# A change to a kernel

A Trainium2 kernel in raw Bass. Each change is traced through the code before it is run; then its result is given, and at the end why.

## The inputs

From the reference program:

~~~python
D_MODEL = 1024
BATCH = 1
SEQ = 256
DEPTH = 1
DEC_BATCH = 8
DEC_SEQ = 4
PAST_LEN = 2048
PAGE_SIZE = 128
N_META = 16
D_HG = D_MODEL // 2
HG_HEADS = 4
HG_DK = D_HG // HG_HEADS
HG_DV = D_HG // HG_HEADS
HG_CHUNK = 16
D_SSM = D_MODEL - D_HG
SSM_GROUP = 16
SSM_GROUPS = D_SSM // SSM_GROUP
SSM_STATE = 64
D_IN = 4 * D_HG + D_SSM
PEER_HEADS = 8
PEER_NKEYS = 128
PEER_EXPERTS = PEER_NKEYS * PEER_NKEYS
PEER_TOPK = 16
PEER_DHALF = 128
PEER_BLOCK = 256
DN_ALPHA = (2.0 * DEPTH) ** 0.25
DN_BETA = (8.0 * DEPTH) ** -0.25
LN_EPS = 1e-5
RMS_EPS = 1e-6
kernel_name = 'hymba_hgrn2_s5_peer_step'
F32 = jnp.float32
~~~

The reference program's inputs, by name, type and shape:

~~~text
x_prompt: float32 [1, 256, 1024]
x_sample: float32 [8, 4, 1024]
state_hgrn: float32 [1, 8, 4, 128, 128]
state_ssm_re: float32 [1, 8, 32, 64]
state_ssm_im: float32 [1, 8, 32, 64]
meta_tokens: float32 [16, 1024]
ln_emb_g: float32 [1024]
ln_emb_b: float32 [1024]
lb_logits: float32 [2, 512]
w_in: float32 [1, 1024, 2560]
b_in: float32 [1, 2560]
hg_norm_g: float32 [1, 512]
ssm_a_re: float32 [1, 32, 64]
ssm_a_im: float32 [1, 32, 64]
ssm_log_dt: float32 [1, 32]
ssm_b_re: float32 [1, 32, 64, 16]
ssm_b_im: float32 [1, 32, 64, 16]
ssm_c_re: float32 [1, 32, 16, 64]
ssm_c_im: float32 [1, 32, 16, 64]
ssm_d: float32 [1, 512]
w_glu: float32 [1, 512, 512]
b_glu: float32 [1, 512]
w_out: float32 [1, 1024, 1024]
ln1_g: float32 [1, 1024]
ln1_b: float32 [1, 1024]
peer_w_q: float32 [1, 1024, 2048]
peer_keys: float32 [1, 8, 2, 128, 128]
peer_u: float32 [1, 16384, 1024]
peer_v: float32 [1, 16384, 1024]
ln2_g: float32 [1, 1024]
ln2_b: float32 [1, 1024]
~~~

## The kernel

This version passes the check below. Parts that the changes do not touch are left out, as marked.

~~~python
from contextlib import ExitStack
import concourse.bass as bass
from concourse import mybir
from concourse.alu_op_type import AluOpType as ALU
ACT = mybir.ActivationFunctionType
F32 = mybir.dt.float32
F32R = mybir.dt.float32r
U8 = mybir.dt.uint8
U32 = mybir.dt.uint32
AX = mybir.AxisListType.X
P = 128
D = 1024
DC = D // P
META, SEQ, NB, NS = 16, 256, 8, 4
NPROMPT = META + SEQ
NSAMP = NB * NS
NT = NPROMPT + NSAMP
TILES = [(0, 128), (128, 128), (256, 48)]
T2P = 16
T2_ROWS = 48
HEADS = 4
DHG = 512
NPAIR = 16
SC = 4
NCH = NT // SC
NCP = NPROMPT // SC
PH = 8
NK = 128
TOPK = 16
NP = NT - META
PTILES = [(0, 128), (128, 128), (256, 32)]
ND = SEQ
NG = 32
QB = 2 * PH
U_ROUND = QB // 4
V_ROUND = U_ROUND + NK // 4
ROUNDS = V_ROUND + NK // 4
V_HALF = 8 * V_ROUND
EXP_ROUND = U_ROUND + 12
G_FIRST = 56
GROUPS = ND // 4
G_ROUND = U_ROUND + G_FIRST // 4
SUM_AT = 104
TAIL = NK - 4
V_ROWS = (QB + NK) * NK
ALPHA = 2.0 ** 0.25
LN_EPS = 1e-5
RMS_EPS = 1e-6
LOWEST = -3.4028234663852886e38
PI_IN = 3.1415925
TWO_PI_HI = 6.28125
TWO_PI_MID = 0.0019350051879882812
TWO_PI_LO = 3.019916050561733e-07
ROUND = 12582912.0
COLS = {}
# ... lines 56 to 58 left out
NCOLS = sum(n for _, n in COLS.values())
def trunk(nc, x_prompt, x_sample, meta, state, cols_in, s5bc, rows_in, masks_in, consts_in,
# ... lines 61 to 63 left out
    with ctx:
        ARENA = 16512
        def at(name, first, shape, dt=F32):
            return nc.alloc_sbuf_tensor_at(name, shape, dt, offset=ARENA + 4 * first)
        def sem(name):
            return ctx.enter_context(nc.semaphore(name))
        bank = [ctx.enter_context(nc.psum_tensor(f"bank{i}", [P, 512], F32)) for i in range(8)]
# ... lines 71 to 107 left out
        iota = at("iota", 40064, [P, P])
# ... lines 109 to 125 left out
        cm_scan = at("cm_scan", 24160, [P, 2, NPAIR, NCP])
        gate_sig = [at(f"gate_sig{t}", first, [P, DHG]) for t, first in enumerate((35552, 36064, 45208))]
        store = at("store", 0, [P, NK, ND])
        xw = at("xw", 40192, [P, 2, DC, NP], F32R)
        raw = at("raw", 44800, [P, 4, D])
        parts = at("parts", 48896, [P, 4, 2, D // 2], F32R)
        scores_s = at("scores_s", 28256, [P, 4, NK])
        idx_f = at("idx_f", 28768, [P, 2, 3, P])
        assert G_FIRST * ND <= 24160
        tk_sc = at("tk_sc", 29536, [P, 2 * PH + 2, TOPK])
        tk_sum = at("tk_sum", 29824, [P, 2 * PH + 2])
        tk_val = at("tk_val", 29856, [P, 4, TOPK])
        tk_idx = at("tk_idx", 29920, [P, 4, TOPK], U32)
        tk_idxf = at("tk_idxf", 29984, [P, 4, TOPK])
        tk_ci = at("tk_ci", 30048, [P, 2, TOPK], U32)
        tk_ab = at("tk_ab", 30080, [P, 2, 2, TOPK], U32)
        tk_abf = at("tk_abf", 30144, [P, 2, 2, TOPK])
        tk_cand = at("tk_cand", 30208, [P, 2, TOPK, TOPK])
        tk_eq = at("tk_eq", 30720, [P, 2, 2, TOPK, TOPK])
        key_s = at("key_s", 31744, [P, 2, NG])
        row_f = at("row_f", 31808, [P, 2, NG])
        sel_s = at("sel_s", 32768, [P, NG])
        row_u = at("row_u", 32800, [P, 2, NG], U32)
        g_s = at("gate_s", 32864, [P, NG])
        a_s = at("a_s", 32896, [P, NG])
        c_s = at("c_s", 32928, [P, NG])
        idx_t = at("idx_t", 32960, [P, 3, ND])
        hot1 = at("hot1", 33728, [P, 2, 4, P])
        hot_g = at("hot_g", 34752, [P, 2, 4, P])
        w_hi = at("w_hi", 33728, [P, 2, ND], F32R)
        w_lo = at("w_lo", 34752, [P, 2, ND], F32R)
        x_s = at("x_samples", 35840, [P, D])
        u_got = [at(f"u_got{k}", 36864 + 1024 * k, [P, D]) for k in range(3)]
        v_got = [at(f"v_got{k}", 36864 + 1024 * k, [P, D]) for k in range(3)] + [at("v_got3", 43264, [P, D])]
        x_res = at("x_res", 40192, [P, 2, D])
        acc_s = at("acc_s", 42240, [P, D])
        iota_ps = bank[4][:, 384:512]
        rows_ln2 = at("rows_ln2", 0, [P, 2, D])
        tail_parts = at("tail_parts", 4096, [P, 4, 2, D // 2], F32R)
        tail_w = at("tail_w", 8192, [P, 2, 2, ND], F32R)
        def v_parts(b, half, a):
            if TAIL <= b < TAIL + 2:
                return tail_parts[:, 2 * (b - TAIL) + half, a, :]
            return parts[:, 2 * (b % 2) + half, a, :]
        def v_weights(b, a):
            if TAIL <= b < TAIL + 2:
                return tail_w[:, b - TAIL, a, :]
            return (w_hi, w_lo)[a][:, b % 2, :]
        taken = [0]
        def vec(n):
            taken[0] += n
            assert taken[0] <= 440
            return small[:, taken[0] - n:taken[0]]
        def col(name):
            a, n = COLS[name]
            return cols[:, a:a + n]
        s5v = [vec(16) for _ in range(22)]
        stats = vec(36)
# ... lines 184 to 187 left out
        JOBS = [("xT", t, i) for t in range(3) for i in range(2)]
# ... lines 189 to 192 left out
        LEVELS = [0, 1, 2, 4, 8, 16, 32, 64]
        def level_tiles(h):
            return [0, 1, 2] if h <= 8 else [0, 1]
        def tiles_before(h):
            return sum(len(level_tiles(k)) for k in LEVELS if 0 < k < h)
        BETWEEN = {h: job for h, job in zip(LEVELS, [("gate", t) for t in range(2)] + [("y", b) for b in range(3)])}
# ... lines 199 to 209 left out
        MIX_ORDER = [2, 0, 1]
# ... lines 211 to 221 left out
        J = {name: n for n, name in enumerate(JOBS)}
# ... lines 223 to 225 left out
        def bank_of(*name):
            return bank[J[name] % 8]
        def computed(eng, *name):
            if name[0] == "Q":
                eng.wait_ge(parts_used, 4 + 2 * (name[1] + 1))
            else:
                eng.wait_ge(ps_full, sum(other[0] != "Q" for other in JOBS[:J[name] + 1]))
        def readout(ins, *name):
            ins.then_inc(ps_read[J[name] % 8], 1)
        def evacuated(eng, *name):
            eng.wait_ge(ps_read[J[name] % 8], J[name] // 8 + 1)
        def x1_parts(t, i, a):
            t0, n = TILES[t]
            m = max(META - t0, 0)
            return (bank_of("x1T", t, i)[:, 0:4 * n].rearrange("p (c n) -> p c n", n=n)[:, :, m:n],
                    xw[:, a, 4 * i:4 * i + 4, t0 + m - META:t0 + n - META])
# ... lines 242 to 286 left out
        ms_ready = sem("ms_ready")
        rms_ready = sem("rms_ready")
        og_ready = sem("og_ready")
        glu_s = sem("glu_s")
        x1_ready = sem("x1_ready")
        xw_ready = sem("xw_ready")
        tk_neg = sem("tk_neg")
        tk_exp = sem("tk_exp")
        idx_ready = sem("idx_ready")
        hi_ready = sem("hi_ready")
        lo_ready = sem("lo_ready")
        parts_used = sem("parts_used")
        gelu_done = sem("gelu_done")
        idxT_full = sem("idxT_full")
        idxT_ready = sem("idxT_ready")
        hots_ready = sem("hots_ready")
        hot_used = sem("hot_used")
        applied = sem("applied")
        copied = sem("copied")
        gelu_bank = sem("gelu_bank")
        u_read = sem("u_read")
        whi_ready = sem("whi_ready")
        wlo_ready = sem("wlo_ready")
        res_back = sem("res_back")
        res_moved = sem("res_moved")
        sel_ready = sem("sel_ready")
        rows_known = sem("rows_known")
        u_row = [sem(f"u_row{k}") for k in range(3)]
        v_row = [sem(f"v_row{k}") for k in range(4)]
        dotted = sem("dotted")
        act_s = sem("act_s")
        c_ready = sem("c_ready")
        v_added = sem("v_added")
        ys_full = sem("ys_full")
        yj_read = sem("yj_read")
        rows2_sem = sem("rows2_sem")
        centred = sem("centred")
        scaled = sem("scaled")
        y_out_ready = sem("y_out_ready")
        y_last_ready = sem("y_last_ready")
        y_sample_ready = sem("y_sample_ready")
        y_full = sem("y_full")
        def chain(eng, s):
            count = [0]
            def link(ins):
                count[0] += 1
                ins.then_inc(s, 1)
                eng.wait_ge(s, count[0])
            return link
        def cmul(eng, link, out, x, a, tmp):
            eng.tensor_tensor(tmp[0], x[0], a[0], ALU.mult)
            eng.tensor_tensor(tmp[1], x[1], a[1], ALU.mult)
            eng.tensor_tensor(tmp[2], x[0], a[1], ALU.mult)
            link(eng.tensor_tensor(tmp[3], x[1], a[0], ALU.mult))
            eng.tensor_tensor(out[0], tmp[0], tmp[1], ALU.subtract)
            link(eng.tensor_tensor(out[1], tmp[2], tmp[3], ALU.add))
        def cmul_conj(eng, link, out, x, a, tmp):
            eng.tensor_tensor(tmp[0], x[0], a[0], ALU.mult)
            eng.tensor_tensor(tmp[1], x[1], a[1], ALU.mult)
            eng.tensor_tensor(tmp[2], x[1], a[0], ALU.mult)
            link(eng.tensor_tensor(tmp[3], x[0], a[1], ALU.mult))
            eng.tensor_tensor(out[0], tmp[0], tmp[1], ALU.add)
            link(eng.tensor_tensor(out[1], tmp[2], tmp[3], ALU.subtract))
        def wide(v, n):
            return v.unsqueeze(2).broadcast_to([P, NPAIR, n])
        masks = mask_words[:, :].bitcast(U8)
        def mask(h, t):
            k = [0, 1, 2, 4, 8, 16].index(h)
            if t < 2:
                m, w, n = masks[:, k * 128:(k + 1) * 128], 128, 128
            else:
                m, w, n = masks[:48, 768 + k * 48:768 + (k + 1) * 48], 48, 48
            return m.unsqueeze(1).broadcast_to([n, HEADS, w])
        w_groups = [(w_in, 2048), (w_in, 512), (w_in, 0), (w_in, 1024), (w_in, 1536),
                    (w_out, 0), (w_out, 512)]
        W_LAST = [("u", 3), ("f", 3), ("q", 3), ("gate", 2), ("gate", 1)]
        W_GROUP = {"u": 0, "f": 1, "q": 2, "v": 3, "gate": 4}
# ... lines 364 to 366 left out
        def side(x, h, t, which):
            t0, n = TILES[t]
            v = x[:, :, t0:t0 + n]
            return v if h == 1 else v.rearrange("p h (b s k) -> p h b s k", s=2, k=h)[:, :, :, which, :]
        def later(x, h, t):
            return side(x, h, t, 1)
        def earlier(x, h, t):
            return side(x, h, t, 0)
# ... lines 375 to 390 left out
        def _(sp):
# ... lines 392 to 396 left out
            def load_w(n):
                if n >= 2:
                    computed(sp, *W_LAST[n - 2])
                w, c0 = w_groups[n]
                sp.dma_start(w_ring[:, n % 2, :, :],
                             w[:, c0:c0 + 512].rearrange("(c p) e -> p c e", p=P)).then_inc(w_loaded[n % 2], 16)
# ... lines 403 to 460 left out
            for g in range(4):
                sp.dma_start(x_s[NG * g:NG * g + NG, :], x_tok[T2P:48, 2, :]).then_inc(res_moved, 16)
            def load_blocks(i, slots=range(4)):
                for s in slots:
                    sp.wait_ge(lo_ready, 8 * i + 2 * (s + 1))
                    sp.dma_start(raw[:, (s + 2) % 4, :], blocks[bass.ds(4 * i + (s + 4), 1)].squeeze(0)
                                 ).then_inc(uv_landed[s], 16)
# ... lines 468 to 478 left out
            sp.wait_ge(y_sample_ready, 1)
            sp.dma_start(y_sample, x_s[0:NG, :]).then_inc(out_sem, 16)
            sp.wait_ge(y_out_ready, 1)
            sp.dma_start(y_prompt[0:P, :], x_res[:, 0, :]).then_inc(out_sem, 16)
# ... lines 483 to 488 left out
        def _(pe):
            def begin(*name):
                n = J[name]
                if n >= 8:
                    pe.wait_ge(ps_read[n % 8], n // 8)
                return bank[n % 8]
            mm = nc.tensor.matmul
            def transposes(name, srcs):
                b = begin(*name)
                for k, (src, n) in enumerate(srcs):
                    last = nc.tensor.transpose(b[:, k * n:(k + 1) * n], src, ident[:n, :n])
                last.then_inc(ps_full, 1)
            def x_transposes(kind, t, halves=(0, 1)):
                t0, n = TILES[t]
                for i in halves:
                    transposes((kind, t, i), [(x_tok[:n, t, (4 * i + c) * P:(4 * i + c + 1) * P], n)
                                              for c in range(4)])
# ... lines 506 to 509 left out
            def weights(n):
                pe.wait_ge(w_loaded[n % 2], 16 * (n // 2 + 1))
                return w_ring[:, n % 2, :, :]
            def project(kind):
                w = weights(W_GROUP[kind])
                for m in range(4):
                    b = begin(kind, m)
                    for c in range(DC):
                        last = mm(b[:, 0:NT], w[:, c, m * P:(m + 1) * P], x_t[:, c, :],
                                  start=c == 0, stop=c == DC - 1)
                    last.then_inc(ps_full, 1)
            def project_tok(kind, t):
                w = weights(W_GROUP[kind])
                t0, n = TILES[t]
                b = begin(kind, t)
                for c in range(DC):
                    last = mm(b[:n, :], x_t[:, c, t0:t0 + n], w[:, c, :], start=c == 0, stop=c == DC - 1)
                last.then_inc(ps_full, 1)
            def pair_products(names, srcs, ws):
                b = [begin(*name) for name in names]
                for c, src in enumerate(srcs):
                    for k in range(2):
                        last = mm(b[k][64 * k:64 * k + T2_ROWS, :], src, ws[k][:, c, :], start=c == 0,
                                  stop=c == DC - 1, tile_position=(0, 64 * k))
                        if c == DC - 1:
                            last.then_inc(ps_full, 1)
# ... lines 536 to 588 left out
            def chunk_outputs(b3):
                for i in range(4):
                    evacuated(pe, "toep", i)
                pe.wait_ge(hin_ready, 1)
                b = begin("y", b3)
                for k, pair in enumerate(range(6 * b3, min(6 * b3 + 6, NPAIR))):
                    o = b[:, k * NCH:(k + 1) * NCH]
                    mm(o, toep[:, pair, :], u4[:, pair, :], start=True, stop=False)
                    for r in range(2):
                        last = mm(o, cpf[:, r, pair, 32:160], h_in[:, r, pair, 0:NCH], start=False, stop=r == 1)
                last.then_inc(ps_full, 1)
# ... lines 600 to 613 left out
            def state_products(t):
                n = TILES[t][1]
                if t == 2:
                    pe.wait_ge(vm_ready, 9)
                evacuated(pe, "kend", t)
                b = begin("S", t)
                for hd in range(HEADS):
                    vv = v_mask[:, 0, hd * P:(hd + 1) * P] if t == 2 else v_tok[:n, t, hd * P:(hd + 1) * P]
                    last = mm(b[:, hd * P:(hd + 1) * P], k_end[:n, t, hd, :], vv, start=True, stop=True)
                last.then_inc(ps_full, 1)
# ... lines 624 to 644 left out
            def sample_outputs(c, g):
                for k in range(2):
                    hd = 2 * k + c
                    o = b[64 * k:64 * k + n, c * P:(c + 1) * P]
                    if g < 0:
                        last = mm(o, att[:n, 2, hd, 0:n], v_tok[:n, 2, hd * P:(hd + 1) * P], start=True,
                                  stop=False, tile_position=(0, 64 * k))
                    else:
                        st = s_samp[:, g - 1, hd, :] if g else s_prompt[:, hd, :]
                        last = mm(o, q_mask[:, g, hd, :], st, start=False, stop=g == 0, tile_position=(0, 64 * k))
                return last
# ... lines 656 to 663 left out
            def sample_state(n):
                j, hd = n // HEADS, n % HEADS
                b = begin("Sb", n)
                mm(b[:, :], k_end[:48, 2, hd, :], v_mask[:, 1 + 4 * j:5 + 4 * j, hd * P:(hd + 1) * P],
                   start=True, stop=True).then_inc(ps_full, 1)
            pe.wait_ge(z_moved, 16 * 16)
            pe.wait_ge(wglu_sem, 16)
# ... lines 671 to 703 left out
            for i in range(2):
                pe.wait_ge(x1_ready, 3 + i)
                x_transposes("x1T", MIX_ORDER[-1], (i,))
            def block_product(b, half, low, cols=NP, second=None):
                for c in range(DC):
                    if c == 4 and second:
                        second()
                    if c % 4 == 0:
                        pe.wait_ge(lo_ready, low(c // 4))
                    w = parts[:, (half + c // 4) % 4, :, (c % 4) * P:(c % 4 + 1) * P]
                    for (a, x) in ((0, 0), (0, 1), (1, 0)):
                        last = mm(b[:, 0:cols], w[:, a, :], xw[:, x, c, 0:cols],
                                  start=(c == 0 and (a, x) == (0, 0)), stop=(c == DC - 1 and a == 1))
                    if c % 4 == 3:
                        last.then_inc(parts_used, 1)
            def inputs_split(i):
                for t in range(3):
                    evacuated(pe, "x1T", t, i)
# ... lines 722 to 740 left out
            def bank_free(k):
                n = max(j for j in range(len(JOBS)) if j % 8 == k)
                pe.wait_ge(ps_read[k], n // 8 + 1)
            def u_block(i, s):
                pe.wait_ge(u_read, 4 * i + (s + 1))
                block_product(bank[(s + 2) % 4], 2 * s, lambda h: 8 * i + (2 * s + h + 1), ND)
            assert J["sc", 3, 2] % 8 == 1
            bank_free(2)
# ... lines 749 to 758 left out
            for s in range(2):
                u_block(G_ROUND - 1, s)
            for t, (t0, n) in enumerate(PTILES[:2]):
                pe.wait_ge(idx_ready, t + 1)
                for a in range(3):
                    last = nc.tensor.transpose(bank[4 + t][:, a * n:(a + 1) * n], idx_f[:n, t, a, :], ident[:n, :n])
                last.then_inc(idxT_full, 1)
            for s in range(2, 4):
                u_block(G_ROUND - 1, s)
            pe.sem_inc(applied, 2)
            pe.sem_inc(copied, 2)
            with pe.Fori(0, GROUPS // 4, 1) as i:
                for s in range(4):
                    turn = s % 2
                    pe.wait_ge(hots_ready, 4 * i + (s + 1))
                    pe.wait_ge(applied, 4 * i + (s + 1))
                    pe.wait_ge(copied, 4 * i + (s + 1))
                    for u in range(4):
                        last = mm(bank[6 + turn][:, u * P:(u + 1) * P], hot1[:, turn, u, :], hot_g[:, turn, u, :],
                                  start=True, stop=True)
                    last.then_inc(hot_used, 1)
                    u_block(i + G_ROUND, s)
            for b in range(G_FIRST + GROUPS, NK):
                u_block(U_ROUND + b // 4, b % 4)
            pe.wait_ge(applied, GROUPS + 2)
            pe.wait_ge(copied, GROUPS + 2)
            def v_block(i, s, first=False):
                pe.wait_ge(wlo_ready, 2 * i + (s + 1))
                for half in range(2):
                    pe.wait_ge(lo_ready, 4 * i + (V_HALF + 2 * s + half + 1))
                    for t in range(2):
                        for k, (w, a) in enumerate(((w_hi, 0), (w_hi, 1), (w_lo, 0))):
                            last = mm(bank[4 + 2 * t + half][:, :], w[:, s, t * P:(t + 1) * P],
                                      parts[:, 2 * s + half, a, :], start=first and k == 0, stop=False,
                                      skip_group_check=True)
                    last.then_inc(parts_used, 1)
            v_block(0, 0, first=True)
            v_block(0, 1)
            with pe.Fori(1, SUM_AT // 2, 1) as i:
# ... lines 798 to 800 left out
            for half in range(2):
                last = mm(bank[0][NG * half:NG * half + NG, :], sel_s[:, :], acc_s[:, half * 512:(half + 1) * 512],
                          start=True, stop=True, tile_position=(0, NG * half))
            last.then_inc(ys_full, 1)
            with pe.Fori(SUM_AT // 2, TAIL // 2, 1) as i:
                for s in range(2):
                    v_block(i, s)
            def tail_products(t, b, half):
                pe.wait_ge(wlo_ready, b + 1)
                pe.wait_ge(lo_ready, V_HALF + 2 * b + half + 1)
                for (w, a) in ((0, 0), (0, 1), (1, 0)):
                    last = mm(bank[4 + 2 * t + half][:, :], v_weights(b, w)[:, t * P:(t + 1) * P], v_parts(b, half, a),
                              start=False, stop=False, skip_group_check=True)
                if b == NK - 1:
                    last.then_inc(y_full, 1)
# ... lines 816 to 822 left out
        def _(act):
            act.dma_start(ident[:, :], consts_in[:, 0:P]).then_inc(consts_sem, 16)
            act.dma_start(lane[:, :], consts_in[:, 2 * P:2 * P + 9 + 2 * DC]).then_inc(consts_sem, 16)
            act.dma_start(iota[:, :], consts_in[:, P:2 * P]).then_inc(consts_sem, 16)
            link = chain(act, ach)
            A = nc.scalar.activation
            def deviation(k, t, n=None, turn=None):
                n = n or TILES[t][1]
                act.wait_ge(ln_var, 3 * k + (t if turn is None else turn) + 1)
                A(rstd[:n, 3 + t:4 + t], rstd[:n, t:t + 1], ACT.Sqrt).then_inc(ln_std, 1)
            def high_part(i, q):
                s = q // 2
                if q % 2 == 0:
                    act.wait_ge(uv_landed[s % 4], 16 * i + 16 * (s // 4 + 1))
                act.wait_ge(parts_used, 8 * i + (q + 1))
                A(parts[:, q % 4, 0, :], raw[:, (s + 2) % 4, (q % 2) * 512:(q % 2 + 1) * 512], ACT.Copy
                  ).then_inc(hi_ready, 1)
# ... lines 840 to 905 left out
            def read_output(t):
                n = TILES[t][1]
                computed(act, "o", t)
                if t == 2:
                    for k in range(2):
                        last = A(o_tok[:n, t, 256 * k:256 * k + 256], bank_of("o", t)[64 * k:64 * k + n, 0:256], ACT.Copy)
                else:
                    last = A(o_tok[:n, t, :], bank_of("o", t)[:n, :], ACT.Copy)
                readout(last, "o", t)
# ... lines 915 to 953 left out
            def read_scores(g):
                for t in range(2):
                    computed(act, "sc", g, t)
                    readout(A(scores[:, t, 4 * g:4 * g + 4, :],
                              bank_of("sc", g, t)[:, :].rearrange("p (m k) -> p m k", k=NK), ACT.Copy), "sc", g, t)
                r = slice(NG * g, NG * g + NG)
                computed(act, "sc", g, 2)
                readout(A(scores_s[r, :, :], bank_of("sc", g, 2)[r, :].rearrange("p (m k) -> p m k", k=NK),
                          ACT.Copy), "sc", g, 2)
# ... lines 963 to 970 left out
            def u_blocks(i, slots=range(4)):
                for s in slots:
                    high_part(i, 2 * s + 4)
                    high_part(i, 2 * s + 5)
                    act.wait_ge(parts_used, 8 * i + (2 * s + 6))
                    A(store[:, bass.ds(4 * i + (s - QB), 1), :].squeeze(1), bank[(s + 2) % 4][:, 0:ND],
                      ACT.Gelu_apprx_tanh).then_inc(u_read, 1)
# ... lines 978 to 988 left out
            def gelu_in_bank(b, n):
                i, s = U_ROUND + b // 4, b % 4
                mine = bank[(s + 2) % 4]
                high_part(i, 2 * s + 4)
                high_part(i, 2 * s + 5)
                act.wait_ge(parts_used, 8 * i + (2 * s + 6))
                if n < ND:
                    A(store[:, b, n:ND], mine[:, n:ND], ACT.Gelu_apprx_tanh).then_inc(gelu_done, 1)
                A(mine[:, 0:n], mine[:, 0:n], ACT.Gelu_apprx_tanh).then_inc(gelu_bank, 1)
            for g in range(GROUPS):
# ... lines 999 to 1003 left out
            for b in range(G_FIRST + GROUPS, NK - 2):
                gelu_in_bank(b, ND)
            act.wait_ge(dotted, NG)
            A(a_s[:, :], a_s[:, :], ACT.Gelu_apprx_tanh).then_inc(act_s, 1)
            act.wait_ge(applied, GROUPS + 2)
# ... lines 1009 to 1013 left out
            def w_high(i, s):
                act.wait_ge(parts_used, 8 * i + (V_HALF + 2 * s + 2))
                A(w_hi[:, s % 2, :], store[:, bass.ds(4 * i + s, 1), :].squeeze(1), ACT.Copy
                  ).then_inc(whi_ready, 1)
            def v_round(i):
                for s in range(2, 6):
                    high_part(i + V_ROUND, 2 * s)
                    high_part(i + V_ROUND, 2 * s + 1)
                    w_high(i, s)
# ... lines 1023 to 1044 left out
        def _(dve):
            link = chain(dve, dch)
            V = dve
            def statistics(x, t, n):
                for i in range(2):
                    last = V.bn_stats(stats[:n, 12 * t + 6 * i:12 * t + 6 * i + 6], x[:, 512 * i:512 * (i + 1)])
                link(last)
                variance(t, n)
            def variance(t, n):
                link(V.bn_aggr(mv[:n, 2 * t:2 * t + 2], stats[:n, 12 * t:12 * t + 12]))
                V.tensor_scalar(rstd[:n, t:t + 1], mv[:n, 2 * t + 1:2 * t + 2], LN_EPS, None,
                                ALU.add).then_inc(ln_var, 1)
            def centre(x, t, n, rows, rows_landed):
                dve.wait_ge(rows_landed, 32)
                link(V.scalar_tensor_tensor(x, x, mv[:n, 2 * t:2 * t + 1], rows[:n, 0, :], ALU.subtract, ALU.mult))
            def scale(x, t, n, rows, turn, ready, pieces=1):
                dve.wait_ge(ln_std, turn)
                link(V.reciprocal(rstd[:n, 3 + t:4 + t], rstd[:n, 3 + t:4 + t]))
                w = D // pieces
                for i in range(pieces):
                    p = slice(w * i, w * i + w)
                    V.scalar_tensor_tensor(x[:, p], x[:, p], rstd[:n, 3 + t:4 + t], rows[:n, 1, p], ALU.mult,
                                           ALU.add).then_inc(ready, 1)
            def layer_norm(x, t, n, rows, k, rows_landed, ready):
                statistics(x, t, n)
                centre(x, t, n, rows, rows_landed)
                scale(x, t, n, rows, 3 * k + t + 1, ready)
            def standardize(t):
                n = TILES[t][1]
                x = x_tok[:n, t, :]
                dve.wait_ge(ln_std, t + 1)
                link(V.reciprocal(rstd[:n, 3 + t:4 + t], rstd[:n, 3 + t:4 + t]))
                V.tensor_scalar(x, x, mv[:n, 2 * t:2 * t + 1], rstd[:n, 3 + t:4 + t], ALU.subtract,
                                ALU.mult).then_inc(x0_ready, 1)
# ... lines 1079 to 1102 left out
            V.tensor_tensor(lbv[:, 0:4], col("lb0"), lbv[:, 20:24], ALU.subtract)
            V.tensor_tensor(lbv[:, 4:8], col("lb1"), lbv[:, 20:24], ALU.subtract).then_inc(lb_arg, 1)
            V.tensor_tensor(den, col("are"), col("are"), ALU.mult)
            link(V.tensor_tensor(t2, col("aim"), col("aim"), ALU.mult))
# ... lines 1107 to 1144 left out
            for m in range(HEADS):
                evacuated(dve, "f", m)
                oml = lbv[:, 16 + m:17 + m]
                V.tensor_scalar(f_t[:, m, :], f_t[:, m, :], oml, lbv[:, 8 + m:9 + m], ALU.mult, ALU.add)
                V.tensor_scalar(k_t[:, m, :], k_t[:, m, :], oml, None, ALU.mult).then_inc(f_pre, 1)
            dve.wait_ge(f_pre, 4)
            V.tensor_copy(pre[:, :, :], f_t[:, :, :])
# ... lines 1152 to 1157 left out
            X = [x_s5[:, r, :, :] for r in range(2)]
            G = [g_s5[:, r, :, :] for r in range(2)]
            H = [h_in[:, r, :, :] for r in range(2)]
            R = [rot[:, r, :, :] for r in range(2)]
            T = [cm_scan[:, r, :, :] for r in range(2)]
# ... lines 1163 to 1211 left out
            def read_between(kind, k):
                b = bank_of(kind, k)
                computed(dve, kind, k)
                if kind == "gate":
                    n = TILES[k][1]
                    last = V.tensor_tensor(gate[:n, k, :], b[:n, :], rows_v[:n, 1, :], ALU.add)
                else:
                    n = min(6, NPAIR - 6 * k)
                    a = slice(6 * k, 6 * k + n)
                    last = V.tensor_tensor(z4[:, a, :], b[:, 0:n * NCH].rearrange("p (a n) -> p a n", n=NCH),
                                           du[:, a, :], ALU.add)
                readout(last, kind, k)
            for m in range(HEADS):
                evacuated(dve, "q", m)
            for lv, h in enumerate(LEVELS[1:]):
# ... lines 1227 to 1240 left out
                V.tensor_tensor(sv[:, :, :, 0, :], sv[:, :, :, 0, :],
                                pv[:, :, :, 1, h - 1:h].broadcast_to(shape), ALU.mult).then_inc(suf_ready, 1)
                dve.wait_ge(suf_ready, lv + 1)
                if h == LEVELS[-1]:
# ... lines 1245 to 1277 left out
            def sample_state(n):
                j, hd = n // HEADS, n % HEADS
                if hd == 0:
                    dve.wait_ge((s0_scaled, s0_scaled_late)[j], 1)
                computed(dve, "Sb", n)
                sg = s_samp[:, 4 * j:4 * j + 4, hd, :]
                readout(V.tensor_tensor(sg, sg, bank_of("Sb", n)[:, :].rearrange("p (g v) -> p g v", v=P), ALU.add),
                        "Sb", n)
# ... lines 1286 to 1304 left out
            def x1_low(t):
                for i in range(2):
                    src, dst = x1_parts(t, i, 1)
                    dve.wait_ge(xw_ready, 2 * MIX_ORDER.index(t) + i + 1)
                    readout(V.tensor_tensor(dst, src, x1_parts(t, i, 0)[1].bitcast(F32), ALU.subtract), "x1T", t, i)
            def residual_input(t):
                n = TILES[t][1]
                link(V.tensor_tensor(x_tok[:n, t, :], x_tok[:n, t, :], rows_emb[:n, 0, :], ALU.mult))
                link(V.tensor_tensor(x_tok[:n, t, :], x_tok[:n, t, :], rows_emb[:n, 1, :], ALU.add))
# ... lines 1314 to 1378 left out
            def prompt_group(g):
                for t in range(2):
                    evacuated(dve, "sc", g, t)
                    retrieve(scores[:, t, 4 * g:4 * g + 4, :], tk_sc[:, PH * t + 2 * g:PH * t + 2 * g + 2, :],
                             idx_f[:, t, 0:2, 32 * g:32 * g + 32])
# ... lines 1384 to 1388 left out
            for c in range(2):
                link(V.scalar_tensor_tensor(row_f[:, c, :], key_s[:, c, :], float(NK), key_s[:, 1 - c, :],
                                            ALU.mult, ALU.add))
            link(V.tensor_scalar(row_f[:, 1, :], row_f[:, 1, :], float(V_ROWS), None, ALU.add))
            V.tensor_copy(row_u[:, :, :], row_f[:, :, :]).then_inc(rows_known, 1)
            V.reduce_sum(sel_s[:, :], ident[:, :].rearrange("p (g t) -> p t g", t=NG), AX).then_inc(sel_ready, 1)
            prompt_group(2)
            prompt_group(3)
            link(V.tensor_copy(tk_sum[:, :], tk_sc[:, :, 0:1].squeeze(2)))
            V.tensor_tensor(tk_sc[:, :, :], tk_sc[:, :, :],
                            tk_sum[:, :].unsqueeze(2).broadcast_to([P, 2 * PH + 2, TOPK]),
                            ALU.subtract).then_inc(tk_neg, 1)
            dve.wait_ge(tk_exp, 1)
            link(V.reduce_sum(tk_sum[:, :], tk_sc[:, :, :], AX))
            link(V.reciprocal(tk_sum[:, :], tk_sum[:, :]))
            for t in range(2):
                V.tensor_tensor(idx_f[:, t, 2, :].rearrange("p (h k) -> p h k", k=TOPK),
                                tk_sc[:, PH * t:PH * t + PH, :],
                                tk_sum[:, PH * t:PH * t + PH].unsqueeze(2).broadcast_to([P, PH, TOPK]),
                                ALU.mult).then_inc(idx_ready, 1)
            link(V.tensor_tensor(g_s[:, :].rearrange("p (h k) -> p h k", k=TOPK), tk_sc[:, 2 * PH:2 * PH + 2, :],
                                 tk_sum[:, 2 * PH:2 * PH + 2].unsqueeze(2).broadcast_to([P, 2, TOPK]), ALU.mult))
            dve.wait_ge(idxT_full, 2)
            for t, (t0, n) in enumerate(PTILES[:2]):
                V.tensor_copy(idx_t[:, :, t0:t0 + n], bank[4 + t][:, 0:3 * n].rearrange("p (a n) -> p a n", n=n))
            V.tensor_copy(iota_ps, iota[:, :]).then_inc(idxT_ready, 1)
            dve.wait_ge(idxT_ready, 1)
            def hots(g):
                if g >= 2:
                    dve.wait_ge(hot_used, g - 1)
                for u in range(4):
                    n = 4 * g + u
                    V.tensor_scalar(hot1[:, g % 2, u, :], iota_ps, idx_t[:, 0, n:n + 1], None, ALU.is_equal)
                    last = V.tensor_scalar(hot_g[:, g % 2, u, :], iota_ps, idx_t[:, 1, n:n + 1], idx_t[:, 2, n:n + 1],
                                           ALU.is_equal, ALU.mult)
                last.then_inc(hots_ready, 1)
            def gate_block(b, n):
                dve.wait_ge(gelu_bank, b - G_FIRST + 1)
                V.tensor_tensor(store[:, b, 0:n], store[:, b, 0:n], bank[(b + 2) % 4][:, 0:n], ALU.mult).then_inc(u_read, 1)
            def apply(g):
                b = G_FIRST + g
                dve.wait_ge(copied, g + 3)
                if g == 0:
                    dve.wait_ge(u_read, 4 + QB + G_FIRST)
                else:
                    dve.wait_ge(gelu_done, g)
                st = store[:, 0:b, 4 * g:4 * g + 4]
                V.tensor_tensor(st, st, bank[6 + g % 2][:, :].rearrange("p (t j) -> p j t", j=NK)[:, 0:b, :],
                                ALU.mult).then_inc(applied, 1)
            def dot(k):
                dve.wait_ge(u_row[k % 3], 16 * (k // 3 + 1))
                V.tensor_tensor_reduce(u_got[k % 3][:, :], u_got[k % 3][:, :], x_s[:, :], 1.0, 0.0,
                                       ALU.mult, ALU.add, accum_out=a_s[:, k:k + 1]).then_inc(dotted, 1)
            dve.wait_ge(res_moved, 16 * 8)
            hots(0)
            for g in range(GROUPS):
                if g + 1 < GROUPS:
                    hots(g + 1)
                if g > 0:
                    gate_block(G_FIRST + g - 1, 4 * g)
                apply(g)
                if g % 2 == 0:
                    dot(g // 2)
            for b in range(G_FIRST + GROUPS - 1, NK - 2):
                gate_block(b, ND)
            dve.wait_ge(act_s, 1)
            V.tensor_tensor(c_s[:, :], a_s[:, :], g_s[:, :], ALU.mult).then_inc(c_ready, 1)
            def w_low(b):
                dve.wait_ge(whi_ready, b + 1)
                V.tensor_tensor(v_weights(b, 1), store[:, b, :], v_weights(b, 0).bitcast(F32), ALU.subtract
                                ).then_inc(wlo_ready, 1)
            w_low(0)
            w_low(1)
            for b in range(NK - 2, NK):
                gate_block(b, ND)
            dve.wait_ge(lo_ready, V_HALF + 4)
            dve.wait_ge(parts_used, V_HALF + 4)
            dve.wait_ge(c_ready, 1)
            def add_row(k):
                dve.wait_ge(v_row[k % 4], 16 * (k // 4 + 1))
                if k == 0:
                    V.tensor_scalar(acc_s[:, :], v_got[0][:, :], c_s[:, 0:1], None, ALU.mult).then_inc(v_added, 1)
                else:
                    dve.wait_ge(v_added, k)
                    V.scalar_tensor_tensor(acc_s[:, :], v_got[k % 4][:, :], c_s[:, k:k + 1], acc_s[:, :], ALU.mult,
                                           ALU.add).then_inc(v_added, 1)
            xs = x_s[0:NG, :]
            for n in range(2, NK):
                for half in range(2):
                    dve.wait_ge(hi_ready, V_HALF + 2 * n + half + 1)
                    V.tensor_tensor(v_parts(n, half, 1), raw[:, (n + 2) % 4, half * 512:half * 512 + 512],
                                    v_parts(n, half, 0).bitcast(F32), ALU.subtract).then_inc(lo_ready, 1)
                w_low(n)
                if n % 3 == 2 and 0 <= n // 3 - 2 < NG:
# ... lines 1483 to 1515 left out
        def _(pool):
            link = chain(pool, pch)
            G = pool
            G.memset(w1[:, :, :, :, :, :].rearrange("p r a j g c -> p (r a j g c)"), 0.0).then_inc(zeroed, 1)
            G.memset(c_pow[:, :, :, :, :, :].rearrange("p r a t g c -> p (r a t g c)"), 0.0).then_inc(zeroed, 1)
            pool.wait_ge(x0_ready, 3)
            G.memset(toep[:, :, :].rearrange("p a s -> p (a s)"), 0.0).then_inc(zeroed, 1)
            pool.wait_ge(abar_ready, 1)
            pool.wait_ge(cols_sem, 32)
            p4 = [pool_tmp[:, k, :].rearrange("p (a c) -> p a c", c=16) for k in range(4)]
            G.tensor_copy(c_cmp[:, 0, :, 0, :], s5raw[:, 2, :, :])
            link(G.tensor_scalar(c_cmp[:, 1, :, 0, :], s5raw[:, 3, :, :], -1.0, None, ALU.mult))
            for t in range(4):
                cmul_conj(G, link, (c_cmp[:, 0, :, t + 1, :], c_cmp[:, 1, :, t + 1, :]),
                     (c_cmp[:, 0, :, t, :], c_cmp[:, 1, :, t, :]), (wide(ar, 16), wide(ai, 16)), p4)
            pool.wait_ge(zeroed, 2)
            for g in range(2):
                h = slice(64 * g, 64 * g + 64)
# ... lines 1534 to 1537 left out
            last.then_inc(cpow_ready, 1)
            pool.wait_ge(cpow_ready, 1)
            rp = [pool_tmp[:, 0, 224:240], pool_tmp[:, 1, 224:240]]
            rq = [pool_tmp[:, 2, 224:240], pool_tmp[:, 3, 224:240]]
# ... lines 1542 to 1561 left out
            G.sem_inc(rot_ready, 1)
            pool.wait_ge(w1_ready, 1)
            pool.wait_ge(hin_ready, 1)
            G.memset(att[:, :, :, :].rearrange("p t h s -> p (t h s)"), 0.0).then_inc(zeroed, 1)
            G.memset(q_mask[:, :, :, :].rearrange("p g h s -> p (g h s)"), 0.0).then_inc(zeroed, 1)
            pool.wait_ge(f_pre, 4)
            for lv, h in enumerate(LEVELS[1:]):
                if lv:
                    pool.wait_ge(suf_ready, lv)
                for t in level_tiles(h):
                    t0, n = TILES[t]
                    if lv:
                        computed(pool, "att", LEVELS[lv], t)
                    G.tensor_tensor(earlier(k_dec, h, t), earlier(k_t, h, t), earlier(suf, h, t), ALU.mult
                                    ).then_inc(k_decayed, 1)
            pool.wait_ge(zeroed, 5)
            pool.wait_ge(q_decayed, tiles_before(P) + 1)
            G.tensor_copy(q_mask[:, 0, :, 0:T2P], q_dec[:, :, 2 * P:NPROMPT])
            for b in range(NB):
                c = T2P + NS * b
                last = G.tensor_copy(q_mask[:, 1 + b, :, c:c + NS], q_dec[:, :, 2 * P + c:2 * P + c + NS])
            last.then_inc(qm_ready, 1)
            computed(pool, "o", 2)
            tot = pre[:, :, NPROMPT:NT].rearrange("p h (b j) -> p b h j", j=NS)[:, :, :, NS - 1:NS]
            for b in range(NB // 2):
                last = G.tensor_tensor(s_samp[:, b, :, :], s_samp[:, b, :, :],
                                       tot[:, b, :, :].broadcast_to([P, HEADS, P]), ALU.mult)
            last.then_inc(s0_scaled, 1)
            def low_part(i, q):
                pool.wait_ge(hi_ready, 8 * i + (q + 1))
                G.tensor_tensor(parts[:, q % 4, 1, :], raw[:, (q // 2 + 2) % 4, (q % 2) * 512:(q % 2 + 1) * 512],
                                parts[:, q % 4, 0, :].bitcast(F32), ALU.subtract).then_inc(lo_ready, 1)
            def fetch_u(k):
                if k >= 3:
                    pool.wait_ge(dotted, k - 2)
                G.indirect_dma_start(u_got[k % 3][:, :], None, u_rows,
                                     bass.IndirectOffsetOnAxis(ap=row_u[:, 0, k:k + 1], axis=0)
                                     ).then_inc(u_row[k % 3], 16)
            with pool.Fori(0, G_ROUND, 1) as i:
                for q in range(8):
                    low_part(i, q)
            pool.wait_ge(rows_known, 1)
            pool.wait_ge(res_moved, 16 * 8)
            for k in range(2):
                fetch_u(k)
            for b in range(G_FIRST, NK + 2):
                low_part(U_ROUND + b // 4, 2 * (b % 4))
                low_part(U_ROUND + b // 4, 2 * (b % 4) + 1)
                k = 2 + (b - G_FIRST) // 2
                if b % 2 == 1 and k < NG:
                    fetch_u(k)
            rows_v_all = blocks.rearrange("b p d -> (b p) d")
            pool.wait_ge(dotted, NG)
            for k in range(NG):
                if k == 3:
                    pool.wait_ge(parts_used, V_HALF + 4)
                if k >= 4:
                    pool.wait_ge(v_added, k - 3)
                G.indirect_dma_start(v_got[k % 4][:, :], None, rows_v_all,
                                     bass.IndirectOffsetOnAxis(ap=row_u[:, 1, k:k + 1], axis=0)
                                     ).then_inc(v_row[k % 4], 16)
            pool.wait_ge(rows2_sem, 32)
            pool.wait_ge(scaled, 1)
            G.tensor_tensor(x_res[:, 0, :], x_res[:, 0, :], rows_ln2[:, 1, :], ALU.add).then_inc(y_out_ready, 1)
def kernel(x_prompt, x_sample, state_hgrn, state_ssm_re, state_ssm_im, meta_tokens, ln_emb_g, ln_emb_b,
# ... lines 1627 to 1632 left out
    def arr(a):
        return np.asarray(a)
    def by_chunk(v):
        return arr(v).reshape(-1, P).T
    def by_state(a):
        a = arr(a)
        a = a.reshape((NPAIR, 2, 64) + a.shape[2:])
        return np.moveaxis(a, 0, 2).reshape((P, NPAIR) + a.shape[3:])
    b_in0 = arr(b_in)[0]
    log_dt = np.repeat(arr(ssm_log_dt)[0][:, None], 64, axis=1)
    d_rows = np.tile(arr(ssm_d)[0].reshape(NPAIR, 32).T, (SC, 1))
# ... lines 1644 to 1657 left out
    last = [m & ((h < 4) | ((s < T2P) & (t < T2P))) for m, h in zip(full, (0, 1, 2, 4, 8))]
# ... lines 1659 to 1661 left out
    consts = np.concatenate([np.eye(P), np.tile(np.arange(P), (P, 1)), group[:, None] == np.arange(9)[None, :],
# ... lines 1663 to 1677 left out
    args = [nc.dram_tensor(k, a.shape, mybir.dt.from_np(a.dtype), kind="ExternalInput").ap()
            for k, a in arrays.items()]
    args += [nc.dram_tensor(f"out_{k}", sh, F32, kind="ExternalOutput").ap() for k, sh in outs.items()]
# ... lines 1681 to 1687 left out
~~~

## The check

Each version is built for the chip and then run in the instruction-level simulator with its race detector on. The run must end, and the outputs must be finite and agree with the reference within bounds. A version can fail by a data race, a semaphore race, a deadlock, NaN or inf, wrong values, a read of memory that it has not written, or a refusal by the build. The simulator fills memory that was never written with NaN and refuses most reads of bytes that still belong to an earlier tile. The race detector takes semaphore waits and drains, with what follows from them, as order. Queue order serves between TensorE's matmuls and transposes, except in the row-tile case below; on another engine it does not order a compute instruction's write after an earlier compute instruction's read, whatever the distance. It also counts as data races, when nothing orders them, two engines on one PSUM bank and 32-partition quadrant, reads included; two matmuls from different row tiles of one tiling mode into one bank and quadrant; and two Pool instructions in which different Q7 cores both read or both write the same 16 partitions, the cores being counted from each operand's start partition. A wait on an engine's compute instruction covers its earlier compute instructions. Most reads of SBUF or PSUM bytes last written under another tensor's name are refused, padding included.

## Change 1, to the kernel above

~~~diff
--- before.py
+++ after.py
@@ -6,6 +6,7 @@
 F32 = mybir.dt.float32
 F32R = mybir.dt.float32r
 U8 = mybir.dt.uint8
+BF16 = mybir.dt.bfloat16
 U32 = mybir.dt.uint32
 AX = mybir.AxisListType.X
 P = 128
@@ -149,17 +150,21 @@
         g_s = at("gate_s", 32864, [P, NG])
         a_s = at("a_s", 32896, [P, NG])
         c_s = at("c_s", 32928, [P, NG])
-        idx_t = at("idx_t", 32960, [P, 3, ND])
-        hot1 = at("hot1", 33728, [P, 2, 4, P])
-        hot_g = at("hot_g", 34752, [P, 2, 4, P])
+        hot1 = at("hot1", 32960, [P, 2, 4, P], BF16)
+        hot_g = at("hot_g", 33472, [P, 2, 4, 3, P], BF16)
+        gate_rest = at("gate_rest", 33472, [P, 2, ND])
+        gate_pair = at("gate_pair", 35008, [P, ND, 3, 2], BF16)
+        idx_pair = at("idx_pair", 40192, [P, 2, DC, 2 * NP], BF16)[:, :, :, 2 * ND:].rearrange(
+            "p a c (j w) -> p a c j w", w=2)
+        hot_low = at("hot_low", 38912, [P, 4, P], BF16)
+        iota_h = at("iota_h", 39168, [P, P], BF16)
         w_hi = at("w_hi", 33728, [P, 2, ND], F32R)
         w_lo = at("w_lo", 34752, [P, 2, ND], F32R)
         x_s = at("x_samples", 35840, [P, D])
-        u_got = [at(f"u_got{k}", 36864 + 1024 * k, [P, D]) for k in range(3)]
+        u_got = [at(f"u_got{k}", 36864 + 1024 * k, [P, D]) for k in range(2)]
         v_got = [at(f"v_got{k}", 36864 + 1024 * k, [P, D]) for k in range(3)] + [at("v_got3", 43264, [P, D])]
         x_res = at("x_res", 40192, [P, 2, D])
         acc_s = at("acc_s", 42240, [P, D])
-        iota_ps = bank[4][:, 384:512]
         rows_ln2 = at("rows_ln2", 0, [P, 2, D])
         tail_parts = at("tail_parts", 4096, [P, 4, 2, D // 2], F32R)
         tail_w = at("tail_w", 8192, [P, 2, 2, ND], F32R)
@@ -299,6 +304,7 @@
         gelu_done = sem("gelu_done")
         idxT_full = sem("idxT_full")
         idxT_ready = sem("idxT_ready")
+        hot_low_ready = sem("hot_low_ready")
         hots_ready = sem("hots_ready")
         hot_used = sem("hot_used")
         applied = sem("applied")
@@ -311,7 +317,7 @@
         res_moved = sem("res_moved")
         sel_ready = sem("sel_ready")
         rows_known = sem("rows_known")
-        u_row = [sem(f"u_row{k}") for k in range(3)]
+        u_row = [sem(f"u_row{k}") for k in range(2)]
         v_row = [sem(f"v_row{k}") for k in range(4)]
         dotted = sem("dotted")
         act_s = sem("act_s")
@@ -774,8 +780,9 @@
                     pe.wait_ge(applied, 4 * i + (s + 1))
                     pe.wait_ge(copied, 4 * i + (s + 1))
                     for u in range(4):
-                        last = mm(bank[6 + turn][:, u * P:(u + 1) * P], hot1[:, turn, u, :], hot_g[:, turn, u, :],
-                                  start=True, stop=True)
+                        for k in range(3):
+                            last = mm(bank[6 + turn][:, u * P:(u + 1) * P], hot1[:, turn, u, :], hot_g[:, turn, u, k, :],
+                                      start=k == 0, stop=k == 2)
                     last.then_inc(hot_used, 1)
                     u_block(i + G_ROUND, s)
             for b in range(G_FIRST + GROUPS, NK):
@@ -1409,18 +1416,52 @@
             link(V.tensor_tensor(g_s[:, :].rearrange("p (h k) -> p h k", k=TOPK), tk_sc[:, 2 * PH:2 * PH + 2, :],
                                  tk_sum[:, 2 * PH:2 * PH + 2].unsqueeze(2).broadcast_to([P, 2, TOPK]), ALU.mult))
             dve.wait_ge(idxT_full, 2)
-            for t, (t0, n) in enumerate(PTILES[:2]):
-                V.tensor_copy(idx_t[:, :, t0:t0 + n], bank[4 + t][:, 0:3 * n].rearrange("p (a n) -> p a n", n=n))
-            V.tensor_copy(iota_ps, iota[:, :]).then_inc(idxT_ready, 1)
+            def gates(t):
+                return bank[4 + t][:, 2 * P:3 * P]
+            def in_pairs(x):
+                return x.unsqueeze(2).broadcast_to([P, P, 2])
+            def part(t, k):
+                return gate_pair[:, P * t:P * t + P, k, :]
+            rest = [[gate_rest[:, k, P * t:P * t + P] for t in range(2)] for k in range(2)]
+            V.tensor_copy(iota_h[:, :], iota[:, :])
+            for t in range(2):
+                for a in range(2):
+                    V.tensor_copy(idx_pair[:, a, 4 * t:4 * t + 4, :, :],
+                                  bank[4 + t][:, a * P:a * P + P].rearrange("p (c j) -> p c j", j=32).unsqueeze(3)
+                                  .broadcast_to([P, 4, 32, 2]))
+                last = V.tensor_copy(part(t, 0), in_pairs(gates(t)))
+            link(last)
+            for t in range(2):
+                last = V.tensor_tensor(rest[0][t], gates(t), part(t, 0)[:, :, 0:1].squeeze(2), ALU.subtract)
+            link(last)
+            for t in range(2):
+                last = V.tensor_copy(part(t, 1), in_pairs(rest[0][t]))
+            link(last)
+            for t in range(2):
+                last = V.tensor_tensor(rest[1][t], rest[0][t], part(t, 1)[:, :, 0:1].squeeze(2), ALU.subtract)
+            link(last)
+            for t in range(2):
+                last = V.tensor_copy(part(t, 2), in_pairs(rest[1][t]))
+            last.then_inc(idxT_ready, 1)
             dve.wait_ge(idxT_ready, 1)
             def hots(g):
                 if g >= 2:
                     dve.wait_ge(hot_used, g - 1)
-                for u in range(4):
-                    n = 4 * g + u
-                    V.tensor_scalar(hot1[:, g % 2, u, :], iota_ps, idx_t[:, 0, n:n + 1], None, ALU.is_equal)
-                    last = V.tensor_scalar(hot_g[:, g % 2, u, :], iota_ps, idx_t[:, 1, n:n + 1], idx_t[:, 2, n:n + 1],
-                                           ALU.is_equal, ALU.mult)
+                if g >= 1:
+                    dve.wait_ge(hots_ready, g)
+                n = 4 * g
+                lanes = iota_h[:, :].rearrange("p (c w) -> p c w", w=2).unsqueeze(1).broadcast_to([P, 4, P // 2, 2])
+                def index(a):
+                    return idx_pair[:, a, n // 32, n % 32:n % 32 + 4, :].unsqueeze(2).broadcast_to([P, 4, P // 2, 2])
+                def pairs(x):
+                    return x.rearrange("p u (c w) -> p u c w", w=2)
+                V.tensor_tensor(pairs(hot_low[:, :, :]), lanes, index(1), ALU.is_equal).then_inc(hot_low_ready, 1)
+                V.tensor_tensor(pairs(hot1[:, g % 2, :, :]), lanes, index(0), ALU.is_equal)
+                dve.wait_ge(hot_low_ready, g + 1)
+                for k in range(3):
+                    last = V.tensor_tensor(pairs(hot_g[:, g % 2, :, k, :]), pairs(hot_low[:, :, :]),
+                                           gate_pair[:, n:n + 4, k, :].unsqueeze(2).broadcast_to([P, 4, P // 2, 2]),
+                                           ALU.mult)
                 last.then_inc(hots_ready, 1)
             def gate_block(b, n):
                 dve.wait_ge(gelu_bank, b - G_FIRST + 1)
@@ -1436,8 +1477,8 @@
                 V.tensor_tensor(st, st, bank[6 + g % 2][:, :].rearrange("p (t j) -> p j t", j=NK)[:, 0:b, :],
                                 ALU.mult).then_inc(applied, 1)
             def dot(k):
-                dve.wait_ge(u_row[k % 3], 16 * (k // 3 + 1))
-                V.tensor_tensor_reduce(u_got[k % 3][:, :], u_got[k % 3][:, :], x_s[:, :], 1.0, 0.0,
+                dve.wait_ge(u_row[k % 2], 16 * (k // 2 + 1))
+                V.tensor_tensor_reduce(u_got[k % 2][:, :], u_got[k % 2][:, :], x_s[:, :], 1.0, 0.0,
                                        ALU.mult, ALU.add, accum_out=a_s[:, k:k + 1]).then_inc(dotted, 1)
             dve.wait_ge(res_moved, 16 * 8)
             hots(0)
@@ -1592,11 +1633,11 @@
                 G.tensor_tensor(parts[:, q % 4, 1, :], raw[:, (q // 2 + 2) % 4, (q % 2) * 512:(q % 2 + 1) * 512],
                                 parts[:, q % 4, 0, :].bitcast(F32), ALU.subtract).then_inc(lo_ready, 1)
             def fetch_u(k):
-                if k >= 3:
-                    pool.wait_ge(dotted, k - 2)
-                G.indirect_dma_start(u_got[k % 3][:, :], None, u_rows,
+                if k >= 2:
+                    pool.wait_ge(dotted, k - 1)
+                G.indirect_dma_start(u_got[k % 2][:, :], None, u_rows,
                                      bass.IndirectOffsetOnAxis(ap=row_u[:, 0, k:k + 1], axis=0)
-                                     ).then_inc(u_row[k % 3], 16)
+                                     ).then_inc(u_row[k % 2], 16)
             with pool.Fori(0, G_ROUND, 1) as i:
                 for q in range(8):
                     low_part(i, q)
~~~

### Trace

1. The diff, in order.
 - A `BF16` name is added.
 - `idx_t` goes. `hot1` and `hot_g` become bf16, and `hot_g` gains a part axis of 3. `gate_rest`, `gate_pair`, `idx_pair`, `hot_low` and `iota_h` are new.
 - `u_got` drops from 3 to 2 slots, and `iota_ps` in bank 4 goes.
 - `hot_low_ready` is added, and `u_row` drops to 2.
 - PE runs three matmuls per token into banks 6 and 7.
 - DVE gets a new setup, a new `hots`, and `dot` modulo 2.
 - Pool's `fetch_u` goes modulo 2.

2. Extents in words.
 - `hot1`: 1024 bf16, 32960..33472.
 - `hot_g`: 3072 bf16, 33472..35008.
 - `gate_rest`: 33472..33984.
 - `gate_pair`: 1536 bf16, 35008..35776, below `x_s` at 35840.
 - `hot_low`: 38912..39168.
 - `iota_h`: 39168..39232.
 - `idx_pair`: rows of 288 words, of which words 256..288 are kept, i.e. `xw` columns 256..287.

 `c_s` ends at 32960, so the low edge is clean.

3. Does `idx_pair` destroy live `xw` data? The remaining products are `u_block`, whose `cols` is `ND` = 256, so they read words 0..255 of each row. The index writes follow `dve.wait_ge(idxT_full, 2)`. Those PE transposes come after every full-width `Q` product in PE order, so the sample columns have been consumed. Later owners of this range include `v_got3`, which waits on `parts_used` at `V_HALF + 4`. That lies behind PE's use of the last hots, which lies behind DVE's reads. This overlap is closed.

4. Do the setup values chain? `part(t, 0)` is written, then `link(last)`. `rest[0]`, `part(t, 1)`, `rest[1]` and `part(t, 2)` each follow a link, and the last is covered by `idxT_ready`. `iota_h` and `idx_pair` come before the first link, which covers earlier instructions. `gate_rest` is last read before that wait, so `hots(0)` may overwrite its bytes with `hot_g`. Each tensor input pair takes at most one operand from PSUM, and the outputs are in SBUF, so the Trainium skill's PSUM page allows them.

5. Values and shapes. Indices below 128 are exact in bf16. For n = 0, 128 and 252 the chunks are 0, 4 and 7, with offsets 0, 0 and 28; a slice of four always fits in 32. Three bf16 residual parts carry about 24 bits of the gate. Operands have a partition dim and three free dims: `[P, 4, 64, 2]`. The group for token u runs k = 0, 1, 2 with `start=k == 0` and finishes before the next u starts in the bank. The next clear therefore interrupts no open sum, and finished data stays.

6. `hots` reuse.
 - For g = 0, `hot_low_ready` reaches 1 and the wait is `g + 1` = 1.
 - For g = 1, `hots_ready` at 1 covers the previous reads of `hot_low`.
 - For g = 2, `hot_used` at 1 frees slot 0.
 - For g = 63, the waits are 62, 63 and 64 respectively, all reachable.

 `v_got[2]` at 38912 is fetched only after `dotted` reaches 32. `dot(31)` runs at g = 62, after `hots(63)` was issued, so that later overlap with `hot_low` and `iota_h` is ordered.

7. Can the two-slot ring deadlock? `fetch_u(k)` for k ≥ 2 sits at b = 2k + 53 and waits for `dot(k - 2)` at g = 2k - 4. That trip needs `gate_block(55 + g)`, i.e. block 2k + 51, and PE's group g, which precedes block 2k + 52. Pool has already made the low parts through block 2k + 53. For k = 2 that is b = 57 against blocks 51 + 4 = 55 and 56; for k = 31 it is b = 115 against 113 and 114. The DMA counts agree: slot k % 2 waits 16 × (k // 2 + 1). The printed lines give no cycle.

8. What held words 38912..39232 before? In the old code `u_got[2]` held 38912..39936, and Pool wrote it only after `pool.wait_ge(res_moved, 16 * 8)`. In the new code the first write is `V.tensor_copy(iota_h[:, :], iota[:, :])`. It is placed before `dve.wait_ge(res_moved, 16 * 8)`, which still stands just above `hots(0)`.

9. What does `res_moved` protect? SP issues four `sp.dma_start(x_s[...], x_tok[T2P:48, 2, :]).then_inc(res_moved, 16)`; four further increments are in left-out lines. `fetch_u` does not touch `x_s`, so Pool's wait is explained only if the moved source, `x_tok`, shares bytes with `u_got`. `x_tok` has three tiles of 1024 words, and `u_got` covered exactly 36864..39936, also three of 1024. Its allocation line is left out, so this is an inference. Under it, tile 2 is 38912..39936, and `iota_h` lies on `x_tok[:, 2, 256:320]`.

10. Does anything else order that write after the DMA reads? DVE's nearest wait is `idxT_full` at 2. PE reaches those transposes through `lo_ready` and `idx_ready`, which rest on `uv_landed` from later SP loads. Those loads are issued after the `x_s` moves, but the Trainium skill's DMA page says completion is not FIFO per issuing engine, and ordering comes from the full completion semaphore. No printed wait on DVE, PE or ACT before this point takes `res_moved`; DVE lines 1314 to 1378 and 1384 to 1388 are left out. So the `iota_h` write on partitions 16..47 and the DMA's read of the same bytes look unordered.

11. Is `hot_low` exposed likewise? Its first write is in `hots(0)`, after the `res_moved` wait, so it is covered. `gate_pair` and the hots use bytes that `idx_t`, `hot1` and `hot_g` occupied. Only `iota_h` was moved ahead of the wait into former `u_got[2]` bytes.

12. Weighing: arithmetic, shapes, ring counts and bank use hold. The remaining fault is the early `iota_h` write against SP's unfinished reads of `x_tok` tile 2, which a race detector would report whatever the actual timing. It depends on the unprinted place of `x_tok`, strongly suggested by Pool's wait. The forecast is a data race.

Verdict before the run: it fails with a data race (chance of passing: 30 in 100).

### Result

The version passed the check. It also gave the right result on a Trainium2 chip.

## Why change 1 passed

A near version read memory that it had not written, or went out of bounds:

~~~text
RuntimeError: Attempt to read data for sbuf tensor parts_111 (id: 68) accessed memory that's potentially conflicting with
  - hot_low_136 (line 68, 
~~~

From that version to this one (the hunks that bear on the fault; 4 others are left out):

~~~diff
--- before.py
+++ after.py
@@ -157,10 +157,10 @@
         idx_pair = at("idx_pair", 40192, [P, 2, DC, 2 * NP], BF16)[:, :, :, 2 * ND:].rearrange(
             "p a c (j w) -> p a c j w", w=2)
-        hot_low = at("hot_low", 52760, [P, 4, P], BF16)
-        iota_h = at("iota_h", 53016, [P, P], BF16)
+        hot_low = at("hot_low", 38912, [P, 4, P], BF16)
+        iota_h = at("iota_h", 39168, [P, P], BF16)
         w_hi = at("w_hi", 33728, [P, 2, ND], F32R)
         w_lo = at("w_lo", 34752, [P, 2, ND], F32R)
         x_s = at("x_samples", 35840, [P, D])
-        u_got = [at(f"u_got{k}", 36864 + 1024 * k, [P, D]) for k in range(3)]
+        u_got = [at(f"u_got{k}", 36864 + 1024 * k, [P, D]) for k in range(2)]
         v_got = [at(f"v_got{k}", 36864 + 1024 * k, [P, D]) for k in range(3)] + [at("v_got3", 43264, [P, D])]
         x_res = at("x_res", 40192, [P, 2, D])
~~~

The easiest break was the placement of the new scratch tensors, because the printed `at(...)` calls name fixed addresses. Rule, from the check text and the message: most reads of bytes last written under another tensor's name are refused.

In the near version, `hot_low` at 52760 holds 4 × 128 bf16, which is 256 words, to 53016. `parts` at 48896 holds 4 × 2 × 512 words, to 52992. They share 232 words, 52760..52992: columns 280 to 511 of slot 3's low half. The refused read named `parts_111` against `hot_low_136`, which is this overlap.

The passing line is `hot_low = at("hot_low", 38912, [P, 4, P], BF16)`. `range(2)` ends `u_got` at 36864 + 2048 = 38912, so neither `hot_low` nor `iota_h` (39168..39232) meets `u_got`. The later owner `v_got[2]`, also at 38912, is fetched after `pool.wait_ge(dotted, NG)`. `dot(31)` follows `hots(63)` on DVE, and the check says a wait on an engine's compute instruction covers its earlier compute instructions.

The four other hunks between the two versions are not printed, and the message names only this overlap.

The trace in hindsight. Step 12's forecast was wrong, and so was step 9's placement or step 10's finding of no order, at least one of the two. Step 9 placed `x_tok` tile 2 at 38912..39936 only because Pool waits on `res_moved` and three tiles match three old `u_got` slots. Step 12 made this guess the forecast. The pass shows that the `iota_h` write and SP's reads of `x_tok` either share no bytes or are ordered. Step 9 already called it an inference.

Step 2 listed the new extents and step 6 closed the `v_got[2]` reuse soundly. The end of `u_got[1]` against 38912 was never stated, though `36864 + 1024 * k` with `range(2)` shows it.

Step 7 has a slip: for k = 2 the trip is g = 0, and `if g > 0:` skips `gate_block`. Block 55 is still needed there, because `apply(0)` reads `store[:, 0:56, 0:4]` after its `u_read` wait. The step also left out the `u_read`, `copied` and `gelu_done` waits in `apply`. Its other counts hold.

To carry over. When scratch tensors move to fixed addresses in a reused arena, add up their ends against every printed tensor still live. Do not forecast a race until both the shared bytes and the missing order are established.
